# A change to a kernel

A Trainium2 kernel in Tile. Each change is traced through the code before it is run; then its result is given, and at the end why.

## The inputs

From the reference program:

~~~python
D_MODEL = 1024
BATCH = 1
SEQ = 256
DEPTH = 2
HEAD_DIM = 64
N_HEADS_MIX = 4
W_MIX = N_HEADS_MIX * HEAD_DIM
N_MIXERS = 4
QBLK = 128
ROPE_THETA = 500000.0
ROPE_DIMS = HEAD_DIM // 4
EPS = 1e-6
NEG = -1e30
BIG = 1e30
NSA_CMP_LEN = 32
NSA_CMP_STRIDE = 16
NSA_CMP_HIDDEN = 2 * HEAD_DIM
NSA_SEL_LEN = 64
NSA_TOPN = 16
NSA_WINDOW = 512
DIL_CONFIGS = ((128, 1), (512, 4), (2048, 16))
FOX_BIAS_INIT = 2.0
D_FF = 2816
N_EXPERTS = 8
TOP_K = 2
N_DENSE_LAYERS = (DEPTH + 1) // 2
N_MOE_LAYERS = DEPTH // 2
IN_SIZES = (W_MIX, 6 * HEAD_DIM, 3 * N_HEADS_MIX, 3 * W_MIX, 3 * W_MIX, 3 * W_MIX, N_HEADS_MIX, N_MIXERS * D_MODEL)
IN_COLS = sum(IN_SIZES)
POS_OFFSET_MAX = 4096
kernel_name = 'hybrid_nsa_dilated_stickbreak_fox_moe'
~~~

The reference program's inputs, by name, type and shape:

~~~text
x: float32 [1, 256, 1024]
c: float32 [1, 1024]
positions: int32 [1, 256]
w_ada: float32 [2, 1024, 6144]
b_ada: float32 [2, 6144]
norm_mix: float32 [2, 1024]
norm_ffn: float32 [2, 1024]
w_in: float32 [2, 1024, 7056]
qk_gain: float32 [2, 8, 64]
nsa_pe_k: float32 [2, 32, 64]
nsa_pe_v: float32 [2, 32, 64]
nsa_ck_w1: float32 [2, 2048, 128]
nsa_ck_w2: float32 [2, 128, 64]
nsa_cv_w1: float32 [2, 2048, 128]
nsa_cv_w2: float32 [2, 128, 64]
fox_bias: float32 [2, 4]
w_branch: float32 [2, 4, 256, 1024]
w_out: float32 [2, 1024, 1024]
ffn_w1: float32 [1, 1024, 2816]
ffn_w3: float32 [1, 1024, 2816]
ffn_w2: float32 [1, 2816, 1024]
router_w: float32 [1, 1024, 8]
moe_w1: float32 [1, 8, 1024, 2816]
moe_w3: float32 [1, 8, 1024, 2816]
moe_w2: float32 [1, 8, 2816, 1024]
~~~

## The kernel

This version passes the check below. Parts that the changes do not touch are left out, as marked.

~~~python
import math
from collections import deque
from contextlib import ExitStack
import numpy as np
import concourse.bass as bass
import concourse.tile as tile
from concourse import mybir
from concourse._compat import with_exitstack
F32 = mybir.dt.float32
F32R = mybir.dt.float32r
I32 = mybir.dt.int32
U32 = mybir.dt.uint32
AF = mybir.ActivationFunctionType
OP = mybir.AluOpType
AX = mybir.AxisListType
PSUM = bass.MemoryType.PSUM
P = 128
D = 1024
S = 256
L = 2
KD = D // P
NH = 4
DH = 64
# ... lines 24 to 27 left out
NEG = -1e30
# ... lines 29 to 64 left out
NQK = 1472
# ... lines 66 to 76 left out
def _consts():
# ... lines 78 to 95 left out
    cm = np.full((P, 2, 32), NEG)
# ... lines 97 to 107 left out
class Stream:
# ... lines 109 to 121 left out
        self.at = {p: i for i, p in enumerate(self.pieces)}
# ... lines 123 to 175 left out
    def _release(self, key):
        _, _, slot, free = self.loaded.pop(key)
# ... lines 178 to 222 left out
class Clock:
# ... lines 224 to 227 left out
        self.tiles = {}
# ... lines 229 to 233 left out
    def box(ap):
        q = ap.ap
        p0 = ap.start_partition()
        row = q[0][0] or 1
# ... lines 238 to 244 left out
    def tile(self, ap):
        n = ap.name
        if n not in self.tiles:
            acc = {}
            t = ap.tensor
            tag = getattr(t, "tag", None)
            if tag is not None:
                h = self.bufs.setdefault(tag, [])
                k = t.tag_meta.bufs
                if len(h) >= k:
                    acc[(0, P, 0, 1 << 30, None, True)] = max(self.tiles[h[-k]].values(), default=0.0)
                h.append(n)
            self.tiles[n] = acc
        return self.tiles[n]
# ... lines 259 to 279 left out
        for (b, recs, wr), bank in zip(accs, banks):
# ... lines 281 to 317 left out
                self.clk.note(self.name, op, o, i, "tile_position" in kw)
            return r
        return call
class Weave:
# ... lines 322 to 326 left out
        self.bank = None
    def add(self, gen, first=False):
# ... lines 329 to 332 left out
    def _step(self, th, force=False):
        gen, ready, wait = th
        t = self.clk.t
        if wait is not None and wait != "sync":
# ... lines 337 to 396 left out
def trunk(ctx, tc, A):
    nc = tc.nc
    clk = Clock(nc)
    pe, dv, sc, gp, sy = clk.pe, clk.dv, clk.sc, clk.gp, clk.sy
# ... lines 401 to 406 left out
    psx = ctx.enter_context(tc.tile_pool(name="psx", bufs=3, space=PSUM))
    psm = ctx.enter_context(tc.tile_pool(name="psm", bufs=2, space=PSUM))
    pst = ctx.enter_context(tc.tile_pool(name="pst", bufs=2, space=PSUM))
    psa = ctx.enter_context(tc.tile_pool(name="psa", bufs=1, space=PSUM))
    def bank(pool, name, tag):
        return pool.tile([P, 512], F32, name=name, tag=tag)
    px = lambda name: bank(psx, name, "x")
# ... lines 414 to 416 left out
    wv.bank = (pt("t0").tensor.tag, 2)
    pa = lambda name: bank(psa, name, "a")
# ... lines 419 to 425 left out
    def ada_ap(key):
        _, l, s, j = key
# ... lines 428 to 479 left out
    kp = kc.enter_context(tc.tile_pool(name="mixc", bufs=1))
    cstm = kp.tile([P, NCST2 - NCST0], F32, name="cstm")
    posi = kp.tile([P, 2], I32, name="posi")
    pe_t = kp.tile([P, L, 2, 16], F32, name="pe_t")
    cw2 = kp.tile([P, L, 2, DH], F32, name="cw2")
    foxb = kp.tile([P, L, NH], F32, name="foxb")
    cos = kp.tile([P, 2, 8], F32, name="cos")
    sin = kp.tile([P, 2, 8], F32, name="sin")
# ... lines 488 to 493 left out
    st.lane("aux")[1].append((wpool, "aux"))
# ... lines 495 to 504 left out
    def C(n, a=0, b=None):
        o, w = CST[n]
        t = cst
        if o >= NCST0:
            t, o = cstm, o - NCST0
        return t[:, o + a:o + (w if b is None else b)]
    ident = C("ident")
    idr = cpool.tile([P, P], F32R, name="idr")
    def rsqrt(y, t, a):
        dv.tensor_scalar(t.bitcast(I32), a.bitcast(I32), 1, None, op0=OP.logical_shift_right)
        dv.tensor_scalar(y.bitcast(I32), t.bitcast(I32), -1.0, float(0x5F3759DF), op0=OP.mult, op1=OP.add)
        for _ in range(3):
# ... lines 517 to 524 left out
    sc.activation(cact, cT, AF.Tanh, scale=0.5)
    dv.scalar_tensor_tensor(cact, cact, 1.0, cT, op0=OP.add, op1=OP.mult)
    dv.tensor_scalar(cact, cact, 0.5, None, op0=OP.mult)
    mod = {}
    def ada_mm(out, w, kk, start, stop):
        for g in range(4):
            pe.matmul(out[32 * g:32 * (g + 1), :], cact[:, kk:kk + 1].to_broadcast([P, 32]),
                      w[:, g * 256:(g + 1) * 256], start=start, stop=stop, tile_position=(0, 32 * g))
# ... lines 533 to 544 left out
    def warm(n):
        if n:
            ps = pm(f"warm{len(warms)}")
            warms.append(ps)
            for _ in range(n):
                pe.matmul(ps[:, 0:P], ident, ident, start=True, stop=True)
    warms = []
    def ada_cols(q, fill=lambda: warm(WARM[0])):
        ps = pa(f"ada0{q}")
        for s in (1, 0):
            w = st.raw(("adac", s, q)).rearrange("p (k n) -> p k n", k=KD)
            for k in range(2):
                for g in range(4):
                    pe.matmul(ps[32 * g:32 * (g + 1), s * S:(s + 1) * S],
                              cact[:, 2 * g + k:2 * g + k + 1].to_broadcast([P, 32]), w[:, 2 * g + k, :],
                              start=k == 0, stop=k == 1, tile_position=(0, 32 * g))
            st.raw_done(("adac", s, q))
        row = sm.tile([P, D], F32, name=f"adarow{q}", tag="adarow", bufs=1)[:, q % 2 * 512:(q % 2 + 1) * 512]
        dv.tensor_copy(row, ps)
        fill()
        ps = pt(f"adas{q}")
        for b in range(4):
            pe.matmul(ps[:, b:b + 1], row[:, b * P:(b + 1) * P], C("sel", 0, 1), start=True, stop=True)
        dv.tensor_tensor(mod0[:, :, 2 * q:2 * q + 2], ps[:, 0:4].rearrange("p (s b) -> p s b", s=2),
                         bada[:, 0, 0:2 * KD].rearrange("p (s d) -> p s d", s=2)[:, :, 2 * q:2 * q + 2], op=OP.add)
    def ada_thread(ls, step):
# ... lines 571 to 576 left out
        for l, s in ls:
# ... lines 578 to 595 left out
            for g in range(4):
                pe.matmul(ps[32 * g:32 * (g + 1), 0:256], C("ones", 0, 32), acc[:, g * 256:(g + 1) * 256], start=True,
                          stop=True, tile_position=(0, 32 * g))
# ... lines 599 to 602 left out
    class Gap:
# ... lines 604 to 609 left out
        def fill(self, n=1):
            for _ in range(n):
                if self.j == 0:
                    self.ps = px(f"adag{self.l}{self.s}")
# ... lines 614 to 628 left out
    def rope_tables():
# ... lines 630 to 632 left out
        dv.tensor_tensor(ang, pf[:, :, None].to_broadcast([P, 2, 8]),
                         C("inv")[:, None, :].to_broadcast([P, 2, 8]), op=OP.mult)
# ... lines 635 to 639 left out
        for bits in (6, 15, 24, None):
            cpart = np.float32(rest if bits is None else math.floor(rest * 2 ** bits) / 2 ** bits)
# ... lines 642 to 654 left out
    class Norm:
# ... lines 656 to 658 left out
        def feed(self, dp):
            sq = sm.tile([P, 512], F32, name=f"sq{self.tag}{dp}", tag="sq", bufs=3)
            sc.activation(sq, xT[:, 2 * dp:2 * dp + 2, :].rearrange("p a t -> p (a t)"), AF.Square)
            if dp == 1:
                gp.tensor_tensor(self.sq[0], self.sq[0], sq, op=OP.add)
            else:
                self.sq.append(sq)
            if dp == 3:
                self.ps = pm(f"nps{self.tag}")
                for n, sq in enumerate(self.sq):
                    for a in range(2):
                        for i in range(2):
                            pe.matmul(self.ps[:, i:i + 1], sq[:, a * S + i * P:a * S + (i + 1) * P], C("ones", 0, 1),
                                      start=(n + a + i == 0), stop=(n + a + i == 4))
        def feed_all(self):
# ... lines 674 to 683 left out
            for i in range(2):
                pe.matmul(self.ps[:, i:i + 1], sq[0][:, i * P:(i + 1) * P], C("ones", 0, 1), start=True, stop=True)
        def stats(self, fill=lambda: None):
# ... lines 687 to 693 left out
            for _ in range(3):
                for i in range(2):
                    c = slice(i, i + 1)
                    dv.scalar_tensor_tensor(t[:, c], y[:, c], m[:, c], y[:, c], op0=OP.mult, op1=OP.mult)
                for i in range(2):
                    c = slice(i, i + 1)
# ... lines 700 to 702 left out
            for i in range(2):
                pe.matmul(self.rb[:, i * P:(i + 1) * P], y[:, i:i + 1].to_broadcast([P, P]), ident, start=True,
                          stop=True)
        def tiles(self, ds, l, which, each=None):
            s = 0 if which == 0 else 3
            g1 = sm.tile([P, KD], F32, name="g1", tag="g1")
            c = slice(ds[0], ds[-1] + 1)
# ... lines 710 to 713 left out
            def first(d):
# ... lines 715 to 718 left out
                if d in on_pool:
                    sc.activation(u, u, AF.Identity, bias=sh[:, d:d + 1])
                    sc.activation(hh[:, d, :], u, AF.Copy)
# ... lines 722 to 724 left out
            for d in ds:
                if d + 1 in ds:
                    first(d + 1)
                if d in on_pool:
                    gp.tensor_tensor(hl[:, d, :], us[d], hh[:, d, :].bitcast(F32), op=OP.subtract)
# ... lines 730 to 732 left out
                if each is not None:
# ... lines 734 to 743 left out
    def tok_part(ps, w, h, ks, n=256):
# ... lines 745 to 750 left out
    def feat_chunk(key, ps):
        for h, w in enumerate(st.halves(key)):
# ... lines 753 to 755 left out
    def tok_chunk(key, ps, n):
        for h, w in enumerate(st.halves(key)):
# ... lines 758 to 760 left out
    def acc_chunk(key, ps4, xh, xl, first, then=None, mid=None):
# ... lines 762 to 764 left out
        if then is None:
            for h, (wh, wl) in enumerate(st.halves(key)):
                for d in range(KD):
                    part(h, d, wh, wl, False)
                if h == 0 and mid is not None:
# ... lines 770 to 775 left out
                    for d in (2 * dp, 2 * dp + 1):
                        part(h, d, *w01[h], h == 1 and d % 2 == 1)
                then(dp)
    def mixer(l, mb, mp, pre):
        qk = mp.tile([P, 2, NQK], F32, name="qk")
        vt = mp.tile([P, 2, NV], F32, name="vt")
# ... lines 782 to 791 stand in the diff
        g3 = gate.rearrange("p i (h g) -> p i h g", g=3)
        G, oT, TP, cm = {}, {}, {}, {}
        done = {}
        has = lambda *ks: (lambda: max(done[k] for k in ks) if all(k in done for k in ks) else False)
        def mark(k):
            done[k] = max(clk.t["dv"], clk.t["sc"]) + clk.HOP
        rx, rP, rT, rO = Ring(3, "cbdsw"), Ring(2, "cbdsw"), Ring(2, "cbdsw"), Ring(2, "cbda")
        rq0, rq1 = Ring(1, "cd"), Ring(1, "ba")
        def evac_tok(ps, c0, n):
            v = ps.rearrange("p (i n) -> p i n", i=2)
            a, b = c0, c0 + n
            if a < NQK:
                e = min(b, NQK)
                sc.activation(qk[:, :, a:e], v[:, :, 0:e - a], AF.Copy)
                sq = mp.tile([P, 2, 256], F32, name="qsq", tag="t2k", bufs=2)
                sc.activation(sq[:, :, 0:e - a], qk[:, :, a:e], AF.Square)
                dv.reduce_sum(ss[:, :, a // DH:e // DH],
                              sq[:, :, 0:e - a].rearrange("p i (h d) -> p i h d", d=DH), axis=AX.X)
            if b > NQK:
                s0 = max(a, NQK)
                sc.activation(vt[:, :, s0 - NQK:b - NQK], v[:, :, s0 - a:b - a], AF.Copy)
        def norm_heads(h0, h1, rows):
            n = h1 - h0
            a = mp.tile([P, 2, 8], F32, name="ha", tag="ha", bufs=2)
            y = mp.tile([P, 2, 8], F32, name="hy", tag="hy", bufs=2)
            t = mp.tile([P, 2, 8], F32, name="ht", tag="ht", bufs=2)
            av, yv, tv = a[:, :, 0:n], y[:, :, 0:n], t[:, :, 0:n]
            dv.tensor_scalar(av, ss[:, :, h0:h1], 1.0 / DH, EPS, op0=OP.mult, op1=OP.add)
            rsqrt(yv, tv, av)
            yield
            q = qk[:, :, h0 * DH:h1 * DH].rearrange("p i (h d) -> p i h d", d=DH)
            dv.tensor_tensor(q, q, yv[:, :, :, None].to_broadcast([P, 2, n, DH]), op=OP.mult)
            yield
            for (r0, r1, gi) in rows:
                q = qk[:, :, r0 * DH:r1 * DH].rearrange("p i (h d) -> p i h d", d=DH)
                dv.tensor_tensor(q, q, gain[:, gi:gi + 1, :][:, None].to_broadcast([P, 2, r1 - r0, DH]), op=OP.mult)
                yield
        def rope(h0, h1):
            n = h1 - h0
            v = qk[:, :, h0 * DH:h1 * DH].rearrange("p i (h d) -> p i h d", d=DH)
            x1, x2 = v[:, :, :, 0:8], v[:, :, :, 8:16]
            ts = mp.tile([P, 512], F32, name="rp", tag="t2k", bufs=2).rearrange("p (j i h d) -> p j i h d", j=4, i=2, h=8)
            t = [ts[:, j, :, 0:n, :] for j in range(4)]
            cb = cos[:, :, None, :].to_broadcast([P, 2, n, 8])
            sb = sin[:, :, None, :].to_broadcast([P, 2, n, 8])
# ... lines 837 to 844 left out
        def transp(name, srcs, tag):
            n = len(srcs)
            ps = pt("ps" + name)
            for j, f in enumerate(srcs):
                for i in range(2):
                    pe.transpose(ps[:, j * S + i * P:j * S + (i + 1) * P], f(i), ident)
            t = mp.tile([P, n, S], F32, name=name, tag=tag)
# ... lines 852 to 868 stand in the diff
        def part(src, c0, n):
            return lambda i: src[:, i, c0:c0 + n]
        def pair(c0):
            return part(qk, c0, P)
        def flip_twice(out, src):
            for j in range(2):
                pe.matmul(out[j * DH:(j + 1) * DH, :], src, ident, start=True, stop=True, tile_position=(0, j * DH))
# ... lines 876 to 891 stand in the diff
            if out is None:
                kp = [None]
                yield lambda: rP.take(1, kp, name)
                Pm = mp.tile([P, 1552], F32, name="P" + name, tag="Pm", bufs=2)
                p0 = Pm[:, 0:512].rearrange("p (h k) -> p h k", h=NH)
                p1 = Pm[:, 512:1536].rearrange("p (h k) -> p h k", h=NH)
            else:
                out, kp = out
                p0, p1 = out[:, :, 0:P], out[:, :, P:384]
            mx = mp.tile([P, 8], F32, name="mx", tag="mx", bufs=2)
            su = mp.tile([P, 8], F32, name="su", tag="su", bufs=2)
            def exps(i, p, hs):
# ... lines 904 to 923 stand in the diff
                s2 = su.rearrange("p (i h) -> p i h", i=2)
                dv.tensor_tensor(s2, s2, gate, op=OP.mult)
            dv.tensor_tensor(p0, p0, su[:, 0:4][:, :, None].to_broadcast([P, NH, P]), op=OP.mult)
            yield
            for a in range(2):
                pp = p1[:, 2 * a:2 * a + 2, :]
                dv.tensor_tensor(pp, pp, su[:, 4 + 2 * a:6 + 2 * a][:, :, None].to_broadcast([P, 2, S]), op=OP.mult)
                yield
            cm["P" + name] = (p0, p1, kp)
        def stick(name):
            s0, s1, tk = cm.pop("S" + name)
            ku, kp = [None], [None]
            both = [None]
            yield lambda: rP.take(2, both, name)
            ku[0], kp[0] = both[0][:1], both[0][1:]
            U = mp.tile([P, 1552], F32, name="U" + name, tag="Pm", bufs=2)
            Pm = mp.tile([P, 1552], F32, name="P" + name, tag="Pm", bufs=2)
            t0 = Pm[:, 0:512].rearrange("p (h k) -> p h k", h=NH)
            t1 = Pm[:, 512:1536].rearrange("p (h k) -> p h k", h=NH)
            u0 = U[:, 0:516].rearrange("p (h k) -> p h k", h=NH)
# ... lines 944 to 953 stand in the diff
            zb = C("zero", 0, 1)
            for t, u, w in ((t0, u0, P), (t1, u1, S)):
                dv.tensor_scalar(u[:, :, 0:w], t, -0.5, 0.5, op0=OP.mult, op1=OP.add)
                dv.tensor_tensor(u[:, :, w - P:w], u[:, :, w - P:w], Mb, op=OP.max)
                yield
                for h in range(NH):
                    dv.tensor_tensor_scan(u[:, h, 0:w][:, ::-1], u[:, h, 0:w][:, ::-1], zb.to_broadcast([P, w]), 1.0,
# ... lines 961 to 963 left out
                for a in range(2):
                    hs = slice(2 * a, 2 * a + 2)
# ... lines 966 to 968 left out
            cm["P" + name] = (t0, t1, kp)
        def pT(name):
            p0, p1, kp = cm.pop("P" + name)
            kt = [None]
            yield lambda: rT.take(1, kt, name)
            yield "sync"
            t = mp.tile([P, 1536], F32, name="T" + name, tag="PT", bufs=2)
            for a in range(2):
                ps = pt(f"t{name}{a}")
                for b in range(2):
                    h = 2 * a + b
                    pe.transpose(ps[:, b * S:b * S + P], p0[:, h, :], ident)
                    pe.transpose(ps[:, b * S + P:b * S + S], p1[:, h, 0:P], ident)
                sc.activation(t[:, a * 512:(a + 1) * 512], ps, AF.Copy)
                yield
            ps = pt(f"t{name}2")
            for h in range(NH):
                pe.transpose(ps[:, h * P:(h + 1) * P], p1[:, h, P:S], ident)
            sc.activation(t[:, 1024:1536], ps, AF.Copy)
            rP.give(kp)
            yield
            cm["T" + name] = (t[:, 0:1024].rearrange("p (h q) -> p h q", h=NH),
                              t[:, 1024:1536].rearrange("p (h q) -> p h q", h=NH), kt)
        def pv(mi, name, parts, extra=None):
            ko_ = [None]
# ... lines 994 to 1015 stand in the diff
            ol = mb.tile([P, 512], F32R, name="ol" + name, tag="ol", bufs=2)
            sc.activation(oh, ps, AF.Copy)
            dv.tensor_tensor(ol, ps, oh.bitcast(F32), op=OP.subtract)
            oT[mi] = (oh, ol, ko_)
            yield
        def compress_in():
            yield "sync"
            ps = pt("cin")
            for n, f in enumerate((part(qk, C_KC, DH), part(vt, V_VC, DH))):
                for i in range(2):
                    flip_twice(ps[:, (2 * n + i) * P:(2 * n + i + 1) * P], f(i))
            for kv in range(2):
                blk = mp.tile([P, 512], F32, name=f"blk{kv}", tag=f"blk{kv}").rearrange("p (j c) -> p j c", j=16)
                gp.memset(blk, 0.0)
                v = ps[:, kv * S:(kv + 1) * S].rearrange("p (c j r) -> p c j r", c=16, j=8)
                for par in range(2):
                    r = slice(par * DH, (par + 1) * DH)
                    for jh in range(2):
                        dv.tensor_tensor(blk[r, jh * 8:jh * 8 + 8, 0:15],
                                         v[r, jh:jh + 15, :, par].rearrange("p c j -> p j c"),
                                         pe_t[r, l, kv, jh * 8:jh * 8 + 8][:, :, None].to_broadcast([DH, 8, 15]),
                                         op=OP.add)
                cm[("blk", kv)] = blk
            yield
        def compress_hidden(kv):
            w = st.raw(("cw", l, kv)).rearrange("p (j n) -> p j n", j=16)
            blk = cm[("blk", kv)]
            ps = pt(f"ch{kv}")
            for r in range(4):
                for g in range(4):
                    j = 4 * r + g
                    pe.matmul(ps[32 * g:32 * (g + 1), 0:P], blk[:, j, :], w[:, j, :], start=(r == 0), stop=(r == 3),
                              tile_position=(0, 32 * g))
            st.raw_done(("cw", l, kv))
            t = mp.tile([P, P], F32, name=f"chs{kv}", tag="chs", bufs=2)
            dv.tensor_copy(t, ps[:, 0:P])
            cm[("hid", kv)] = t
        def compress_out():
            ps = pt("ch2")
            for kv in range(2):
                pe.matmul(ps[:, kv * 32:(kv + 1) * 32], cm[("hid", kv)], C("sel"), start=True, stop=True)
            x = mp.tile([P, 64], F32, name="gx", tag="gx", bufs=1)
            y = mp.tile([P, 64], F32, name="gy", tag="gy", bufs=1)
# ... lines 1059 to 1063 left out
            sc.activation(y, y, AF.Tanh, scale=math.sqrt(2 / math.pi))
            yield
            dv.scalar_tensor_tensor(y, y, 1.0, x, op0=OP.add, op1=OP.mult)
            gb = mp.tile([P, 6, 32], F32, name="gb")
            dv.tensor_scalar(gb[:, 0, :], y[:, 0:32], 0.5, None, op0=OP.mult)
            dv.tensor_scalar(gb[:, 2:6, :], y[:, 32:64][:, None, :].to_broadcast([P, 4, 32]), 0.5, None, op0=OP.mult)
            w2d = mp.tile([P, 2, DH], F32, name="w2d")
            gp.tensor_copy(w2d, cw2[:, l, 0][:, None, :].to_broadcast([P, 2, DH]))
# ... lines 1072 to 1076 left out
            kc = mp.tile([P, 2, 32], F32, name="ckc")
            vc = mp.tile([P, NH, DH], F32, name="cvc")
            gp.memset(kc, 0.0)
            gp.memset(vc, 0.0)
            for j in range(2):
                sc.activation(kc[j * DH:(j + 1) * DH, j, :], ps[j * DH:(j + 1) * DH, 0:32], AF.Copy)
            for h in range(NH):
                sc.activation(vc[32 * h:32 * (h + 1), h, :], ps[32 * h:32 * (h + 1), 64:128], AF.Copy)
            cm["kc"], cm["vc"] = kc, vc
            yield
        def cmp_attn():
            kc, q = cm["kc"], TP["anr"]
# ... lines 1089 to 1091 left out
            ps = px("cs")
# ... lines 1093 to 1096 left out
            pc = mp.tile([P, 512], F32, name="pc", tag="blk0")[:, 0:256].rearrange("p (i h k) -> p i h k", i=2, h=NH)
            for i in range(2):
                dv.scalar_tensor_tensor(pc[:, i], ps[:, i * P:(i + 1) * P].rearrange("p (h k) -> p h k", h=NH), 0.125,
                                        C("cmask", i * 32, i * 32 + 32)[:, None, :].to_broadcast([P, NH, 32]),
                                        op0=OP.mult, op1=OP.add)
            rx.give(tk)
            mx = mp.tile([P, 8], F32, name="cmx", tag="cmx", bufs=2)
            su = mp.tile([P, 8], F32, name="csu", tag="csu", bufs=2)
            f = pc.rearrange("p i h k -> p (i h) k")
            dv.tensor_reduce(mx, f, axis=AX.X, op=OP.max)
            dv.tensor_tensor(f, f, mx[:, :, None].to_broadcast([P, 8, 32]), op=OP.subtract)
# ... lines 1108 to 1110 left out
            dv.reduce_sum(su, f, axis=AX.X)
            dv.reciprocal(su, su)
            s2 = su.rearrange("p (i h) -> p i h", i=2)
            dv.tensor_tensor(s2, s2, g3[:, :, :, 0], op=OP.mult)
            dv.tensor_tensor(s2, s2, C("valid")[:, :, None].to_broadcast([P, 2, NH]), op=OP.mult)
            dv.tensor_tensor(f, f, su[:, :, None].to_broadcast([P, 8, 32]), op=OP.mult)
            yield
            yield "sync"
            ps = pt("ct")
            for i in range(2):
                pe.transpose(ps[:, i * P:(i + 1) * P], pc[:, i].rearrange("p h k -> p (h k)"), ident)
            t = mp.tile([P, 512], F32, name="pcT", tag="blk1")[:, 0:S]
            sc.activation(t, ps[:, 0:S], AF.Copy)
# ... lines 1124 to 1131 stand in the diff
            lf = mp.tile([P, 2, NH], F32, name="lf")
            dv.tensor_tensor(x, vt[:, :, V_DF:V_DF + NH], foxb[:, l][:, None, :].to_broadcast([P, 2, NH]), op=OP.add)
            dv.scalar_tensor_tensor(y, x, -1.0, x, op0=OP.mult, op1=OP.max)
            yield
            sc.activation(y, y, AF.Exp, scale=-1.0)
# ... lines 1137 to 1141 left out
            kp = [None]
            yield lambda: rP.take(1, kp, "d")
            yield "sync"
            FBt = mp.tile([P, 1552], F32, name="FB", tag="Pm", bufs=2)
            FB = FBt[:, 0:1536].rearrange("p (h k) -> p h k", h=NH)
            for a in range(2):
                ps = pt(f"fb{a}")
                for b in range(2):
                    h = 2 * a + b
                    o = b * S
                    pe.matmul(ps[:, o:o + P], lf[:, 0, h:h + 1].to_broadcast([P, P]), C("U"), start=True, stop=True)
                    pe.matmul(ps[:, o + P:o + S], lf[:, 0, h:h + 1].to_broadcast([P, P]), C("ones"), start=True,
                              stop=False)
                    pe.matmul(ps[:, o + P:o + S], lf[:, 1, h:h + 1].to_broadcast([P, P]), C("U"), start=False, stop=True)
                v = ps.rearrange("p (b k) -> p b k", b=2)
                Cb = C("C")[:, None, :].to_broadcast([P, 2, P])
                f = FB[:, 2 * a:2 * a + 2, :]
                dv.tensor_tensor(f[:, :, 0:P], v[:, :, 0:P], Cb, op=OP.add)
                sc.activation(f[:, :, P:S], v[:, :, 0:P], AF.Copy)
# ... lines 1161 to 1168 stand in the diff
            return lambda kt, h: vt[:, kt, c0 + (0 if shared else h * DH):c0 + (0 if shared else h * DH) + DH]
        def unit_c():
            yield has("ck")
            yield "sync"
            yield from scores("c", cqT, ckT)
            rq0.give(cm["rq0c"])
            yield from stick("c")
            yield from pT("c")
            yield has("in10")
            yield from pv(0, "c", [(cm["Tc"], vv(V_C))])
        def unit_b():
            yield has("in3")
            yield from norm_heads(0, 8, [(0, 4, 4), (4, 8, 5)])
            yield from rope(0, 8)
            tk = [None]
            yield lambda: rq1.take(1, tk, "b")
            yield "sync"
            yield transp("bq", [pair(C_BQ), pair(C_BQ + P)], "qT1")
            yield transp_k("bk", [pair(C_BK), pair(C_BK + P)], "kT1", flip_once)
# ... lines 1188 to 1194 stand in the diff
            yield from pv(1, "b", [(cm["Tb"], vv(V_B))])
        def unit_d():
            yield has("in7")
            yield from norm_heads(15, 23, [(15, 19, 6), (19, 23, 7)])
            tk = [None]
            yield lambda: rq0.take(1, tk, "d")
            yield "sync"
            yield transp("dq", [pair(C_DQ), pair(C_DQ + P)], "qT0")
            yield transp_k("dk", [pair(C_DK), pair(C_DK + P)], "kT0", flip_once)
            yield has("in11")
            yield from fox()
            yield "sync"
# ... lines 1207 to 1213 stand in the diff
            yield has("in5")
            yield from norm_heads(8, 15, [(8, 12, 0), (12, 13, 2), (13, 14, 3), (14, 15, 1)])
            mark("kc")
            yield "sync"
            yield transp("anr", [pair(C_AQ), pair(C_AQ + P)], "anr")
            yield from rope(8, 14)
            mark("ra")
        def unit_a():
# ... lines 1222 to 1226 left out
            yield transp_k("kk", [part(qk, C_KS, DH), part(qk, C_KW, DH)], "kT1", flip_twice)
            yield has("in11")
            sc.activation(gate, vt[:, :, V_AG:V_AG + 12], AF.Tanh, scale=0.5)
            dv.tensor_scalar(gate, gate, 0.5, 0.5, op0=OP.mult, op1=OP.add)
            yield
# ... lines 1232 to 1243 stand in the diff
        def unit_cmp():
            yield has("in7", "kc")
            yield from compress_in()
            for kv in range(2):
                key = ("cw", l, kv)
# ... lines 1249 to 1253 left out
            yield from compress_out()
            yield has("anr", "gate")
            yield "sync"
            yield from cmp_attn()
        tk0 = [None]
        rq0.take(1, tk0, "c")
        cm["rq0c"] = tk0
# ... lines 1261 to 1268 left out
            feat_chunk(("in", l, 0), ps)
        sc.activation(cqT, ps, AF.Copy)
        wv.main()
        if "pck" in pre:
            ps = pre["pck"]
# ... lines 1274 to 1280 stand in the diff
            c0 = j * 256
            n = min(256, NTOK - c0)
            if f"pt{j}" in pre:
                ps = pre[f"pt{j}"]
            else:
# ... lines 1286 to 1290 left out
        for it in mixf[l]:
            if it[0] == "mg":
                ps = pm(f"mg{it[2]}")
                feat_chunk(it, ps)
                g = mp.tile([P, 512], F32, name=f"G{it[2]}", tag="G", bufs=6)
                sc.activation(g, ps, AF.Tanh, scale=0.5)
                G[it[2]] = g
                wv.main()
            else:
                mi = it[2]
                wv.until(lambda: mi in oT)
                oh, ol, kt = oT.pop(mi)
                w01 = st.both(it)
                for b in range(4):
# ... lines 1305 to 1315 left out
                    else:
                        t2 = mp.tile([P, 512], F32, name="brt", tag="t2k", bufs=2)
                        dv.scalar_tensor_tensor(t2, g, 1.0, ps, op0=OP.add, op1=OP.mult)
                        gp.tensor_tensor(mv, mv, t2, op=OP.add)
                    if b == 3:
                        rO.give(kt)
# ... lines 1322 to 1336 left out
    def halve(l, merged, j):
# ... lines 1338 to 1340 left out
        sc.activation(mh, mv, AF.Copy, scale=0.5)
        dv.scalar_tensor_tensor(ml, mv, 0.5, mh.bitcast(F32), op0=OP.mult, op1=OP.subtract)
# ... lines 1343 to 1352 left out
    def ffn(fp, norm_next, gap):
# ... lines 1354 to 1356 left out
        def up(j):
# ... lines 1358 to 1368 left out
            sc.activation(ah, a, AF.Copy)
# ... lines 1370 to 1384 left out
    def moe(fp, nf, gap, consts):
# ... lines 1386 to 1391 left out
        sc.activation(rwh, rw, AF.Copy)
        dv.tensor_tensor(rwl, rw, rwh.bitcast(F32), op=OP.subtract)
        xe = mb.tile([P, 2, KD, SLOTS], F32R, name="xe", tag="merged")
        half = lambda e: 0 if e % 2 == 0 else 1 + e // 2 % 2
        def X(e):
            if half(e) == 2:
                return xe[:, 0], xe[:, 1]
            c = slice(half(e) * SLOTS, (half(e) + 1) * SLOTS)
# ... lines 1400 to 1408 left out
        def flipped(b):
            for (i, n), ps in flips.items():
                sc.activation((th, tl)[n][:, i, b * 512:(b + 1) * 512], ps, AF.Copy)
        def each(d):
            if d == 0:
                for i, n, bank_ in ((0, 0, px), (0, 1, px), (1, 0, pa), (1, 1, pt)):
# ... lines 1415 to 1423 left out
        for i in range(2):
            pe.transpose(lg[:, i * 8:(i + 1) * 8], lgT[:, i * P:(i + 1) * P], C("ident", 0, NE)[0:NE, :])
# ... lines 1426 to 1443 left out
        io = iota[:, S:S + NE][:, None, :].to_broadcast([P, 2, NE])
        for c, mk in enumerate((m1, m2)):
            dv.tensor_tensor(mk, io, f8[:, :, c:c + 1].to_broadcast([P, 2, NE]), op=OP.is_equal)
        dv.tensor_tensor(msk, m1, m2, op=OP.add)
        ps = pm("pos")
        pe.matmul(ps[:, 0:8], us, msk[:, 0], start=True, stop=True)
        pe.matmul(ps[:, 8:16], C("ones"), msk[:, 0], start=True, stop=False)
# ... lines 1451 to 1457 left out
        def gates():
            for i in range(2):
                pe.matmul(ps[:, 16:24], C("ones"), msk[:, i], start=i == 0, stop=i == 1)
            dv.tensor_reduce(cnt[:, 0:1], ps[:, 16:24], axis=AX.X, op=OP.max)
# ... lines 1462 to 1470 left out
        def onehot(e, off):
            dv.tensor_tensor(ohv, iota[:, off:off + SLOTS][:, None, None, :].to_broadcast([P, 2, 2, SLOTS]),
                             pos[:, :, e:e + 2][:, :, :, None].to_broadcast([P, 2, 2, SLOTS]), op=OP.is_equal)
        def flip_oh(e, tag, res):
            def f():
# ... lines 1476 to 1483 left out
                sc.activation(ohT, ps[:, 0:S], AF.Copy)
# ... lines 1485 to 1487 left out
        def gather(e):
            def pick(b, n):
                def f():
                    first = e == 0
                    ps = (px if first and n else pt)(f"g{e}{b}{n}")
# ... lines 1493 to 1498 left out
                    for k in range(2):
                        o = X(e + k)[n][:, 2 * b:2 * b + 2, :]
                        if first and n:
                            dv.tensor_copy(o, v[:, :, k])
                        else:
                            sc.activation(o, v[:, :, k], AF.Copy)
                return f
            return [pick(b, n) for b in range(4) for n in range(2)]
        def scale_y(banks, gs, tag):
            out = []
            for n in range(2):
                yh = mb.tile([P, 512], F32R, name=f"yh{tag}{n}", tag="oh", bufs=2)
                yl = mb.tile([P, 512], F32R, name=f"yl{tag}{n}", tag="ol", bufs=2)
                sc.activation(yh, banks[n], AF.Copy, scale=gs[:, 0:1])
                dv.scalar_tensor_tensor(yl, banks[n], gs[:, 0:1], yh.bitcast(F32), op0=OP.mult, op1=OP.subtract)
                out.append((yh, yl))
            return out
        def scatter_steps(yy, ohT, tag, final=None):
            def part(b):
                def f():
# ... lines 1519 to 1524 left out
                    if final is None:
                        t2 = sm.tile([P, 512], F32, name=f"sa{tag}{b}", tag="sq", bufs=3)
                        for t in range(2):
                            sc.activation(t2[:, t * S:(t + 1) * S], ps[:, t * S:(t + 1) * S], AF.Copy,
                                          scale=mod[(1, 5)][:, 2 * b + t:2 * b + t + 1])
# ... lines 1530 to 1544 left out
        more = deque()
        ybanks, acts, atT = {}, {}, {}
        def up_half(e, j, wi, ps):
            Xh, Xl = X(e)
            for h, (wh, wl) in enumerate(st.halves(("e1" if wi == 0 else "e3", e, j))):
# ... lines 1550 to 1555 left out
        def flip_act(e, j):
            a = acts.pop((e, j))
            p2 = pt(f"at{e}_{j}")
            for t in range(2):
                pe.transpose(p2[:, t * P:(t + 1) * P], a[:, t * P:(t + 1) * P], ident)
            at = sm.tile([P, 512], F32R, name=f"ath{e}_{j}", tag="sq", bufs=3)
            ath, atl = at[:, 0:256], at[:, 256:512]
            sc.activation(ath, p2[:, 0:256], AF.Copy)
            dv.tensor_tensor(atl, p2[:, 0:256], ath.bitcast(F32), op=OP.subtract)
            atT[(e, j)] = (ath, atl)
        def down(e, j):
            if j == 0:
                ybanks[e] = [px(f"y{e}_{n}") for n in range(2)]
            ath, atl = atT.pop((e, j))
            for h, (wh, wl) in enumerate(st.halves(("e2", e, j))):
# ... lines 1571 to 1574 left out
        for i, (e, j) in enumerate(pairs):
            if j == 0 and e % 2 and e + 1 < NE:
                more.append(lambda e=e: onehot(e + 1, 0))
                more.extend(gather(e + 1))
            ps = pm(f"u{e}_{j}")
            up_half(e, j, 0, ps)
            s = sm.tile([P, 512], F32, name=f"es{e}_{j}", tag="sq", bufs=3)[:, 0:256]
# ... lines 1582 to 1660 left out
        ps = {n: px(n) for n in ("pcq", "pck", "pt0")}
# ... lines 1662 to 1703 left out
    for l in range(L):
        nf = Norm(f"f{l}")
        with ExitStack() as mc:
            mp = mc.enter_context(tc.tile_pool(name=f"mix{l}", bufs=1, reuse_waits="tile"))
# ... lines 1708 to 1745 left out
def host_arrays(inputs):
    f = {k: np.asarray(v) for k, v in inputs.items()}
    def cols(w, n):
# ... lines 1749 to 1764 left out
    t0 = 512 + 9 * 256
# ... lines 1766 to 1797 left out
~~~

## The check

Each version is built for the chip and then run in the instruction-level simulator with its race detector on. The run must end, and the outputs must be finite and agree with the reference within bounds. A version can fail by a data race, a semaphore race, a deadlock, NaN or inf, wrong values, a read of memory that it has not written, or a refusal by the build. The simulator fills memory that was never written with NaN and refuses most reads of bytes that still belong to an earlier tile. Tile gives a tile its slot at its first write; tiles of one tag take their slots in the order in which the code first writes them, while other ready work may be reordered; a deadlock over slots is found when the kernel is built.

## Change 1, to the kernel above

~~~diff
--- before.py
+++ after.py
@@ -782,10 +782,7 @@
         gain = mp.tile([P, 8, DH], F32, name="gain")
         sy.dma_start(gain, A["qk_gain"][l].partition_broadcast(P))
         cqT = mp.tile([P, 2, S], F32, name="cqT", tag="qT0")
-        kT = {n: mp.tile([P, 2, 2, S], F32, name=n) for n in ("kT0", "kT1")}
-        for t in kT.values():
-            gp.memset(t, 0.0)
-        ckT = kT["kT0"]
+        ckT = mp.tile([P, 2, S], F32, name="ckT", tag="kT0")
         ss = mp.tile([P, 2, 23], F32, name="ss")
         merged = mb.tile([P, KD, S], F32, name="merged")
         gate = mp.tile([P, 2, 12], F32, name="gate")
@@ -852,17 +849,13 @@
             sc.activation(t, ps[:, :n * S], AF.Copy)
             TP[name] = t
             mark(name)
-        def key_blocks(t, ps):
-            for j in range(2):
-                r = slice(j * DH, (j + 1) * DH)
-                sc.activation(t[r, :, j, :], ps[r, :].rearrange("p (a k) -> p a k", a=2), AF.Copy)
         def transp_k(name, srcs, tag, flip):
             ps = pt("ps" + name)
             for j, f in enumerate(srcs):
                 for i in range(2):
                     flip(ps[:, j * S + i * P:j * S + (i + 1) * P], f(i))
-            t = kT[tag]
-            key_blocks(t, ps)
+            t = mp.tile([P, 2, S], F32, name=name, tag=tag)
+            sc.activation(t, ps.rearrange("p (a k) -> p a k", a=2), AF.Copy)
             TP[name] = t
         def flip_once(out, src):
             pe.transpose(out, src, ident)
@@ -876,16 +869,19 @@
         def scores(name, q, k, kshared=None):
             tk = [None]
             yield lambda: rx.take(3, tk, name)
-            s0 = px(name + "s0")
+            s0 = [px(name + "s0a"), pa(name + "s0b")]
             s1 = [px(name + "s1a"), px(name + "s1b")]
-            for p in range(2):
-                kt = k[:, p if kshared is None else kshared]
-                pe.matmul(s0[:, p * S:(p + 1) * S], q[:, p, 0:P], kt[:, :, 0:P], start=True, stop=True)
-            yield
-            for p in range(2):
-                kt = k[:, p if kshared is None else kshared]
-                pe.matmul(s1[p], q[:, p, P:S], kt, start=True, stop=True)
-                yield
+            def prod(out, h, q0, n):
+                p, j = divmod(h, 2)
+                r = slice(j * DH, (j + 1) * DH)
+                pe.matmul(out, q[r, p, q0:q0 + P], k[r, p if kshared is None else kshared, 0:n], start=True, stop=True,
+                          tile_position=(j * DH, 0))
+            for h in range(NH):
+                prod(s0[h % 2][:, h // 2 * P:(h // 2 + 1) * P], h, 0, P)
+            yield
+            for h in range(NH):
+                prod(s1[h % 2][:, h // 2 * S:(h // 2 + 1) * S], h, P, S)
+            yield
             cm["S" + name] = (s0, s1, tk)
         def softmax(name, m0, m1, gate=None, out=None):
             s0, s1, tk = cm.pop("S" + name)
@@ -904,20 +900,22 @@
                 for h in hs:
                     j = i * 4 + h
                     sc.activation(p[:, h, :], p[:, h, :], AF.Exp, bias=mx[:, j:j + 1], accum_out=su[:, j:j + 1])
-            dv.scalar_tensor_tensor(p0, s0.rearrange("p (h k) -> p h k", h=NH), 0.125, m0, op0=OP.mult, op1=OP.add)
+            for a in range(2):
+                dv.scalar_tensor_tensor(p0[:, a::2, :], s0[a][:, 0:S].rearrange("p (h k) -> p h k", h=2), 0.125, m0(a),
+                                        op0=OP.mult, op1=OP.add)
             dv.tensor_reduce(mx[:, 0:4], p0, axis=AX.X, op=OP.max, negate=True)
             yield
             exps(0, p0, range(4))
             yield
             for a in range(2):
-                pp = p1[:, 2 * a:2 * a + 2, :]
+                pp = p1[:, a::2, :]
                 dv.scalar_tensor_tensor(pp, s1[a].rearrange("p (h k) -> p h k", h=2), 0.125, m1(a), op0=OP.mult,
                                         op1=OP.add)
                 if a == 1:
                     rx.give(tk)
-                dv.tensor_reduce(mx[:, 4 + 2 * a:6 + 2 * a], pp, axis=AX.X, op=OP.max, negate=True)
+                dv.tensor_reduce(mx[:, 4 + a:8:2], pp, axis=AX.X, op=OP.max, negate=True)
                 yield
-                exps(1, p1, (2 * a, 2 * a + 1))
+                exps(1, p1, (a, a + 2))
                 yield
             dv.reciprocal(su, su)
             if gate is not None:
@@ -944,10 +942,11 @@
             u1 = U[:, 516:1544].rearrange("p (h k) -> p h k", h=NH)
             gp.memset(u0[:, :, P:P + 1], 1.0)
             gp.memset(u1[:, :, S:S + 1], 1.0)
-            sc.activation(t0, s0.rearrange("p (h k) -> p h k", h=NH), AF.Tanh, scale=0.0625)
-            yield
             for a in range(2):
-                sc.activation(t1[:, 2 * a:2 * a + 2, :], s1[a].rearrange("p (h k) -> p h k", h=2), AF.Tanh, scale=0.0625)
+                sc.activation(t0[:, a::2, :], s0[a][:, 0:S].rearrange("p (h k) -> p h k", h=2), AF.Tanh, scale=0.0625)
+            yield
+            for a in range(2):
+                sc.activation(t1[:, a::2, :], s1[a].rearrange("p (h k) -> p h k", h=2), AF.Tanh, scale=0.0625)
                 yield
             rx.give(tk)
             Mb = C("M")[:, None, :].to_broadcast([P, NH, P])
@@ -994,22 +993,30 @@
             yield lambda: rO.take(1, ko_, name)
             yield "sync"
             ps = pt("o" + name)
-            n_mm = 0
-            for p in range(2):
-                for i in range(2):
+            def run(ops):
+                for n in range(len(ops[0])):
+                    for j in range(2):
+                        cols, q0, lh, rh = ops[j][n]
+                        out = ps[j * DH:(j + 1) * DH, :].rearrange("p (a q) -> p a q", a=2)[:, cols, q0:]
+                        pe.matmul(out, lh, rh, start=(n == 0), stop=(n == len(ops[0]) - 1), tile_position=(0, j * DH))
+            if extra is not None:
+                ops = ([], [])
+                for j in range(2):
+                    for (t0, t1, _), v in parts:
+                        ops[j].append((slice(0, 2), 0, v(0, 0), t0[:, j::2, :]))
+                        ops[j].append((slice(0, 2), P, v(1, 0), t1[:, j::2, :]))
+                    for p in range(2):
+                        ops[j].append((slice(p, p + 1), 0, *extra(2 * p + j)))
+                run(ops)
+            else:
+                for p in range(2):
+                    ops = ([], [])
                     for j in range(2):
                         h = 2 * p + j
-                        out = ps[j * DH:(j + 1) * DH, p * S + i * P:p * S + (i + 1) * P]
-                        ops = []
                         for (t0, t1, _), v in parts:
-                            ops.append((v(0, h), t0[:, h, i * P:(i + 1) * P]))
-                            if i:
-                                ops.append((v(1, h), t1[:, h, :]))
-                        if extra is not None:
-                            ops.append(extra(h, i))
-                        for n, (lh, rh) in enumerate(ops):
-                            pe.matmul(out, lh, rh, start=(n == 0), stop=(n == len(ops) - 1), tile_position=(0, j * DH))
-                        n_mm += len(ops)
+                            ops[j].append((slice(p, p + 1), 0, v(0, h), t0[:, h:h + 1, :]))
+                            ops[j].append((slice(p, p + 1), P, v(1, h), t1[:, h:h + 1, :]))
+                    run(ops)
             for (_, _, kt), _ in parts:
                 rT.give(kt)
             oh = mb.tile([P, 512], F32R, name="oh" + name, tag="oh", bufs=2)
@@ -1124,8 +1131,8 @@
             cm["pcT"] = t
             mark("pcT")
             yield
-        def cmp_extra(h, i):
-            return (cm["vc"][:, h, :], cm["pcT"][:, i * P:(i + 1) * P])
+        def cmp_extra(h):
+            return (cm["vc"][:, h, :], cm["pcT"][:, None, :])
         def fox():
             x = mp.tile([P, 2, NH], F32, name="fx", tag="fx", bufs=1)
             y = mp.tile([P, 2, NH], F32, name="fy", tag="fy", bufs=1)
@@ -1161,8 +1168,8 @@
                 dv.tensor_tensor(f[:, :, S:384], v[:, :, P:S], Cb, op=OP.add)
                 yield
             cm["FB"] = (FB, kp)
-        def caus0():
-            return C("C")[:, None, :].to_broadcast([P, NH, P])
+        def caus0(a):
+            return C("C")[:, None, :].to_broadcast([P, 2, P])
         def caus1(a):
             return C("zero", 0, S)[:, None, :].to_broadcast([P, 2, S])
         def vv(c0, shared=False):
@@ -1188,7 +1195,7 @@
             yield "sync"
             yield from scores("b", TP["bq"], TP["bk"])
             rq1.give(tk)
-            yield from softmax("b", C("ln0")[:, None, :].to_broadcast([P, NH, P]),
+            yield from softmax("b", lambda a: C("ln0")[:, None, :].to_broadcast([P, 2, P]),
                                lambda a: C("ln1")[:, None, :].to_broadcast([P, 2, S]))
             yield from pT("b")
             yield has("in9")
@@ -1207,7 +1214,7 @@
             yield from scores("d", TP["dq"], TP["dk"])
             rq0.give(tk)
             FB, kp = cm["FB"]
-            yield from softmax("d", FB[:, :, 0:P], lambda a: FB[:, 2 * a:2 * a + 2, P:384], out=(FB, kp))
+            yield from softmax("d", lambda a: FB[:, a::2, 0:P], lambda a: FB[:, a::2, P:384], out=(FB, kp))
             yield from pT("d")
             yield from pv(2, "d", [(cm["Td"], vv(V_D))])
         def prep_a():
@@ -1232,12 +1239,12 @@
             mark("gate")
             yield "sync"
             yield from scores("s", TP["ar"], TP["kk"], 0)
-            yield from softmax("s", caus0(), caus1, g3[:, :, :, 1])
+            yield from softmax("s", caus0, caus1, g3[:, :, :, 1])
             yield "sync"
             yield from scores("w", TP["ar"], TP["kk"], 1)
             rq1.give(tk)
             yield from pT("s")
-            yield from softmax("w", caus0(), caus1, g3[:, :, :, 2])
+            yield from softmax("w", caus0, caus1, g3[:, :, :, 2])
             yield from pT("w")
             yield has("pcT")
             yield from pv(3, "a", [(cm["Ts"], vv(V_VS, True)), (cm["Tw"], vv(V_VW, True))], cmp_extra)
@@ -1274,7 +1281,7 @@
         else:
             ps = pm("pck")
             feat_chunk(("in", l, 1), ps)
-        key_blocks(ckT, ps)
+        sc.activation(ckT, ps.rearrange("p (a k) -> p a k", a=2), AF.Copy)
         mark("ck")
         wv.main()
         for j in range(10):
~~~

### Trace

1. The hunks in order.
- `ckT`: the zeroed [P,2,2,S] key tiles go; a tagged [P,2,S] tile, tag "kT0".
- `transp_k`: `key_blocks` goes; a fresh tile per call under "kT0" or "kT1", one ScalarE copy.
- `scores`: `s0` becomes a `px` bank plus a `pa` bank; per-head matmuls on 64 rows with `tile_position=(j * DH, 0)`.
- `softmax`: reads `s0[a]` and `s1[a]` into heads `a::2`; `mx` columns strided.
- `stick`: the same head mapping for `t0`, `t1`.
- `pv`: new `run`, wider outputs, `start=(n == 0)`, one `pt` bank.
- `cmp_extra`, `caus0`, the "b", "d", "s", "w" callers: masks become functions of `a`.
- Main thread: `ckT` written by one ScalarE copy.

2. Key tiles. `ckT` is written whole by `sc.activation(ckT, ps.rearrange("p (a k) -> p a k", a=2), AF.Copy)` before `mark("ck")`, and `unit_c` begins with `has("ck")`. In `transp_k` the loops j, i = 0,1 fill columns 0:128, 128:256, 256:384, 384:512 of `ps`; `flip_twice` writes partitions 0:64 and 64:128, so the copy reads only written bytes. Can the tag slot deadlock? The pool has `bufs=1`. "dk" takes "kT0" after `rq0.take`, and `rq0.give(cm["rq0c"])` follows `scores("c")`, the only reader of `ckT` shown. "bk" and "kk" share "kT1" under `rq1`; unit a's take lies in lines left out, its give follows `scores("w")`. The removed memsets were GpSimd writes to these tiles only; no other wait goes with them. SBUF use shrinks by 2 x 2 KiB per partition.

3. Score matmuls. h=0: p=0, rows 0:64, `s0[0][:, 0:128]`. h=1: rows 64:128, `s0[1][:, 0:128]`. h=2: p=1, rows 0:64, `s0[0][:, 128:256]`. h=3: rows 64:128, `s0[1][:, 128:256]`. For `s1` the same with 256 columns: h=2 ends at 512 in `s1[0]`, one bank. Operands start at partition `j * DH`, matching the row position; the output starts at partition 0. Do two row tiles meet in a bank? The Trainium skill, "PSUM — Partial Sum Buffer", states that different row tiles must not access one bank at once. Bank index and row tile are both `h % 2`, so each of the four tiles is written by one row tile only. Every matmul has `start=True, stop=True`, so nothing accumulates; a second start clears bits and leaves head 0's data in place.

4. Does a bank reused by the next `scores` call change row tile unguarded? Three `px` tiles per call rotate over 3 slots; each new tile waits for the release of the old one, which depends on its VectorE or ScalarE reader, and that reader waited for the old matmuls. That chain orders them.

5. The `pa` bank, `bufs=1`. `rx.take(3, ...)` admits one `scores` at a time. `s0[1]` is last read in the first `softmax` loop (or the first `stick` loop), traced before `rx.give(tk)`, so the next `pa(name + "s0b")` follows its predecessor's readers in program order. The other printed users are `ada_cols` and `each(d)` in `moe`, both outside `mixer`. The bank used by `ada_thread` is allocated in lines left out, so no conflict with it can be shown.

6. Softmax mapping. `s0[a][:, 0:S]` viewed as (2,128) holds heads a and a+2, as does `p0[:, a::2, :]`; columns 256:512 of these banks are never read. Both a=0,1 run before `tensor_reduce(mx[:, 0:4], p0)`. For `s1`: a=0 writes `mx[:, 4:8:2]` = columns 4, 6; `exps(1, p1, (0, 2))` uses j=4, 6. a=1 writes 5, 7 and uses 5, 7. All 8 `su` columns are written before the reciprocal. For "d", `p0[:, a::2]` and `FB[:, a::2, 0:P]` are the same elements, an exact in-place operation. Each instruction has one PSUM input. `stick` fills `t0` and `t1` for all four heads before the scans.

7. `pv` without `extra`. For p=0, `ops[j]` has two entries. Issue order: n=0, j=0, start, partitions 0:64, columns 0:256; n=0, j=1, start, partitions 64:128; n=1, j=0 and j=1 without start, columns 128:256. Does j=1's start break j=0's group? The same PSUM page gives the cleared region as the bank times the quadrants written: j=0 owns quadrants 0-1, j=1 owns 2-3, so they are independent. For p=1 the starts clear the bits of finished p=0 columns, data kept, then write 256:512 and accumulate on 384:512. Queries 0:128 get key tile 0 only, queries 128:256 get both tiles, as in the old loop. Shapes: `out` [64,1,256] against `t0[:, h:h + 1, :]` [128,1,256]; [64,1,128] against `t1` [128,1,128].

8. `pv` with `extra`. Six entries per j. n=0: start, all 512 columns, moving `t0[:, j::2, :]` [128,2,256], heads j and j+2, which land at a=0,1, that is h = 2a + j. 512 columns fit one bank. n=1: columns 128:256 and 384:512, bits set by n=0, accumulate. n=2, 3 repeat this for "w". n=4: p=0, columns 0:256, `vc[:, j, :]` against `pcT[:, None, :]` [128,1,256]; n=5: p=1, columns 256:512, `vc[:, 2 + j, :]`, stop. `v(0, 0)` is right for all heads since `shared=True` ignores h. The tuple from `*extra(...)` gives four fields. All these matmuls use 128 rows, so no row-tile pair arises; matmuls complete in program order according to the Trainium skill, "TensorE: Matmul & The Clock Gate".

9. Operand legality. Strided moving operands step along the free dimension only (512 elements for `t0`, 256 for `t1`); outputs are [64,2,128] with step 256 inside one bank. In n=0 the output is a contiguous 512 while the moving pattern is (2,256); counts agree. A group whose later matmuls cover part of the first one's columns is sound under the written-bit rule, which the simulator follows; whether the builder adds its own group check, the Trainium skill does not say.

10. Thread timing. `scores` yields twice instead of three times, which alters the interleave. `Ts` and `Tw` still hold both "PT" slots until `rT.give`, and `run` has no yield, so `ps` stays within one step. The `Weave` and `Ring` bodies are left out.

11. Weighing. No printed line shows a fault in mapping, accumulation or slot order. The remaining risks are an unseen holder of the `pa` bank during `mixer` and a builder check on partial-column accumulation. The riskiest new access is the row-tiled score matmul, closed by `s0[h % 2]` and `s1[h % 2]` matching `j`. The forecast is a pass.

Verdict before the run: it passes the check (chance of passing: 70 in 100).

### Result

The version passed the check.

## Why change 1 passed

A near version failed with a data race:

~~~text
PsumBankConflict: PSUM bank conflict (core 0): PE WRITE(cs0_664) and the earlier PE WRITE(cs0_664) both use PSUM bank 0, partitions 0-31, and nothing orders them: the earlier instruction is PE instruction #325 and engine PE is only synchronized with PE instructions through #274. PSUM collision: two Tensor Engine matmuls from different row tiles (stationary operands at SBUF partitions 0 and 64, tiling mode 64x128) write the same PSUM bank quadrant (partitions 0-127 and 0-127) without ordering. The PE array runs different row tiles of one tiling mode concurrently; on trn2 this is NRT error 1004 (PSUM_COLLISION) at 4 or more fp32 columns per matmul and silently wrong sums at 1-2 columns.
[cut]
~~~

From that version to this one (the hunks that bear on the fault; 6 others are left out):

~~~diff
--- before.py
+++ after.py
@@ -870,5 +870,5 @@
             tk = [None]
             yield lambda: rx.take(3, tk, name)
-            s0 = px(name + "s0")
+            s0 = [px(name + "s0a"), pa(name + "s0b")]
             s1 = [px(name + "s1a"), px(name + "s1b")]
             def prod(out, h, q0, n):
@@ -877,14 +877,9 @@
                 pe.matmul(out, q[r, p, q0:q0 + P], k[r, p if kshared is None else kshared, 0:n], start=True, stop=True,
                           tile_position=(j * DH, 0))
-            for h in (0, 1, 2):
-                if h == 1:
-                    prod(s1[1][:, 0:S], 1, P, S)
-                else:
-                    prod(s0[:, h * P:(h + 1) * P], h, 0, P)
-            prod(s1[0][:, 0:S], 0, P, S)
-            prod(s1[1][:, S:512], 3, P, S)
-            prod(s1[0][:, S:512], 2, P, S)
-            for h in (1, 3):
-                prod(s0[:, h * P:(h + 1) * P], h, 0, P)
+            for h in range(NH):
+                prod(s0[h % 2][:, h // 2 * P:(h // 2 + 1) * P], h, 0, P)
+            yield
+            for h in range(NH):
+                prod(s1[h % 2][:, h // 2 * S:(h // 2 + 1) * S], h, P, S)
             yield
             cm["S" + name] = (s0, s1, tk)
~~~

The likeliest break is the per-head score matmul in `prod`. It contracts over 64 rows with `tile_position=(j * DH, 0)`, so even heads use the row tile at SBUF partition 0 and odd heads the one at 64. All of them write PSUM partitions 0-127. The deciding rule comes from the Trainium skill, "PSUM — Partial Sum Buffer": different row tiles must not access one bank at once, and software must synchronize them. The message states the same rule.

The near version kept `s0 = px(name + "s0")` for all four heads. It wrote heads 0 and 2 with one `s1` matmul between them, then three more `s1` matmuls, then `for h in (1, 3)` into the same bank at other columns. The message names two PE writes to `cs0_664` from partitions 0 and 64. The pair is likely head 1 against head 0 or 2 (#325). Neither the spacing nor the disjoint columns ordered them.

Here `s0 = [px(name + "s0a"), pa(name + "s0b")]` with `s0[h % 2]` and `s1[h % 2]` makes the tile index equal `j`, so each bank sees one row tile. The kernel before the change also held four heads in one `s0`. Its matmuls there used all 128 rows against zero-padded key blocks, so no row tiles existed. This version was not run on the chip.

The trace in hindsight. The forecast was right. Step 3 decided it: it asked whether two row tiles meet in a bank and closed the question with bank index and row tile both being `h % 2`, the point where the near version failed. Steps 2, 5 and 10 rested on left-out lines: unit a's `rq1` take, the bank of `ada_thread`, and the `Ring` and `Weave` bodies. The pass settles two doubts, for the build and simulator only. No other holder of the `pa` bank blocks `mixer`, and the builder accepts the partial-column accumulation of steps 7 to 9.

To carry over. When a change splits a 128-row matmul into row tiles of one tiling mode through `tile_position`, list which row tile writes each PSUM bank quadrant and check that every bank quadrant has only one, or that a wait or an explicit drain orders the two. Disjoint columns or other matmuls of the same tiling mode issued in between do not order two row tiles.
